# A change to a kernel

A Trainium2 kernel in raw Bass. Each change is traced through the code before it is run; then its result is given, and at the end why.

## The inputs

From the reference program:

~~~python
D_MODEL = 2048
BATCH = 1
SEQ = 256
DEPTH = 1
CHUNK = 64
QBLOCK = 128
EPS = 1e-6
MLA_HEADS = 8
MLA_NOPE = 128
MLA_ROPE = 64
MLA_V = 128
MLA_QK = MLA_NOPE + MLA_ROPE
Q_LORA = 512
KV_LORA = 256
ROPE_THETA = 10000.0
DSA_HEADS = 8
DSA_HD = 128
IDX_HEADS = 16
IDX_HD = 64
DSA_TOPK = 256
REL_BUCKETS = 32
REL_MAX_DIST = 128
PEER_HEADS = 8
PEER_NKEYS = 128
PEER_EXPERTS = PEER_NKEYS * PEER_NKEYS
PEER_DKEY = 256
PEER_TOPK = 16
MIX_WIDTH = MLA_HEADS * MLA_V + DSA_HEADS * DSA_HD
IN_SPLITS = (Q_LORA, KV_LORA, MLA_ROPE,
             DSA_HEADS * DSA_HD, DSA_HEADS * DSA_HD, DSA_HEADS * DSA_HD,
             IDX_HEADS * IDX_HD, IDX_HD, IDX_HEADS)
IN_WIDTH = sum(IN_SPLITS)
IN_OFFSETS = tuple(int(o) for o in np.cumsum(IN_SPLITS)[:-1])
kernel_name = "hybrid_mla_dsa_peer_block"
_drawn_inputs = setup_inputs
def setup_inputs(seed: int = 0) -> dict:
    key = jax.random.key(seed)
    ks = jax.random.split(key, 20)
    f32 = jnp.float32
    def nrm(k, shape, scale):
        return jax.random.normal(k, shape, f32) * scale
    def gain(k, shape):
        return 1.0 + 0.01 * jax.random.normal(k, shape, f32)
    return {
        "x": nrm(ks[0], (BATCH, SEQ, D_MODEL), 1.0),
        "g_attn": gain(ks[1], (DEPTH, D_MODEL)),
        "w_in": nrm(ks[2], (DEPTH, D_MODEL, IN_WIDTH), D_MODEL ** -0.5),
        "g_cq": gain(ks[3], (DEPTH, Q_LORA)),
        "g_ckv": gain(ks[4], (DEPTH, KV_LORA)),
        "w_uq": nrm(ks[5], (DEPTH, Q_LORA, MLA_HEADS * MLA_QK), Q_LORA ** -0.5),
        "w_ukv": nrm(ks[6], (DEPTH, KV_LORA, MLA_HEADS * (MLA_NOPE + MLA_V)), KV_LORA ** -0.5),
        "g_mla_q": gain(ks[7], (DEPTH, MLA_QK)),
        "g_mla_k": gain(ks[8], (DEPTH, MLA_QK)),
        "g_dsa_q": gain(ks[9], (DEPTH, DSA_HD)),
        "g_dsa_k": gain(ks[10], (DEPTH, DSA_HD)),
        "rel_bias": nrm(ks[11], (REL_BUCKETS, DSA_HEADS), 0.5),
        "w_o": nrm(ks[12], (DEPTH, MIX_WIDTH, D_MODEL), MIX_WIDTH ** -0.5),
        "g_ffn": gain(ks[13], (DEPTH, D_MODEL)),
        "w_pq": nrm(ks[14], (DEPTH, D_MODEL, PEER_HEADS * PEER_DKEY), D_MODEL ** -0.5),
        "sub_keys": nrm(ks[15], (DEPTH, PEER_HEADS, 2, PEER_NKEYS, PEER_DKEY // 2), (PEER_DKEY // 2) ** -0.5),
        "u_tab": nrm(ks[16], (DEPTH, PEER_EXPERTS, D_MODEL), D_MODEL ** -0.5),
        "v_tab": nrm(ks[17], (DEPTH, PEER_EXPERTS, D_MODEL), PEER_HEADS ** -0.5),
    }
def setup_inputs(seed=0):
    import zlib
    import numpy as np
    out = dict(_drawn_inputs(seed))
    spreads = {}
    factors = {'g_cq': 8.0,
     'g_ckv': 7.848,
     'g_mla_q': 8.0,
     'g_mla_k': 8.0,
     'g_dsa_q': 41.918,
     'g_dsa_k': 42.111,
     'g_ffn': 24.16,
     'rel_bias': 6.302}
    for name, (base, spread) in spreads.items():
        noise = np.random.default_rng([zlib.crc32(name.encode()), seed]).standard_normal(out[name].shape)
        drawn = base * np.exp(spread * noise) if base else spread * noise
        out[name] = __import__('jax').numpy.asarray(drawn.astype(out[name].dtype))
    for name, factor in factors.items():
        out[name] = (out[name] * factor).astype(out[name].dtype)
    return out
~~~

## The kernel

This version passes the check below. Parts that the changes do not touch are left out, as marked.

~~~python
import math
from contextlib import ExitStack
import concourse.bass as bass
import numpy as np
from concourse import mybir
def build_block(nc, io):
    F32 = mybir.dt.float32
    F32R = mybir.dt.float32r
    U32 = mybir.dt.uint32
    BF16 = mybir.dt.bfloat16
    ALU = mybir.AluOpType
    ACT = mybir.ActivationFunctionType
    AX = mybir.AxisListType.X
    ds = bass.ds
    P = 128
    SEQ, D = io["x"].shape
    TT = SEQ // P
    KD = D // P
    IN_W = io["w_in"].shape[1]
    QL, CKV, ROPE = 512, 256, 64
    NH, NOPE, HD = 8, 128, 128
# ... lines 22 to 24 left out
    TOPK, NKEY = 16, 128
# ... lines 26 to 36 left out
    SKEW = 16
    PIECE = UNIT // 2
    NRAW, NPART = 4, 4
    N_IN = -(-IN_W // 512)
    LAST_W = IN_W - 512 * (N_IN - 1)
    U_IN, U_WO, U_PQ = 8 * N_IN, 8 * (D // 512), 2 * 16
    NX = 4
    HOT = 4 * 3 * P
# ... lines 45 to 49 left out
    N_DN = SEQ - P
# ... lines 51 to 53 left out
    FIRST_G = NKEY - 2 * N_GRP
    V_FULL = 6
    SKIP, LAST_ROW = 32768.0, NKEY * NKEY - 1
    assert N_DN == P and N_DN % 4 == 0 and FIRST_G % 4 == 0
    with ExitStack() as ctx:
        def sb(name, shape, dt=F32):
            return ctx.enter_context(nc.sbuf_tensor(name, shape, dt))
        def sem(name):
            return ctx.enter_context(nc.semaphore(name))
        with ExitStack() as split_ctx:
            def split_sb(name, shape):
                return split_ctx.enter_context(nc.sbuf_tensor(name, shape, F32R))
            hT_hi = split_sb("hT_hi", [P, KD, SEQ])
# ... lines 67 to 73 stand in the diff
        acts = sb("acts", [P, NKEY * SEQ])
        early = sb("early", [P, HOT + 2 * N_DN])
        gate_hi = sb("gate_hi", [P, N_DN], F32R)
        gate_low = sb("gate_low", [P, 4 * P])
        raw_all = sb("raw", [P, NRAW * UNIT])
        raw = [raw_all[:, UNIT * i:UNIT * i + UNIT] for i in range(NRAW)]
        ident = sb("ident", [P, P])
        iota = sb("iota", [P, P])
        eps = sb("eps", [P, 1])
        gains = sb("gains", [P, 2 * KD + 10])
        slotT = sb("slotT", [P, 3, N_DN])
        sel = sb("sel", [P, 3 * N_PICK])
        stat = sb("stat", [P, 288])
# ... lines 87 to 93 stand in the diff
        rope_gain = early[:, 1408:1536].rearrange("p (f c) -> p f c", f=2)
        diag, ones = early[:, 0:P], early[:, P:2 * P]
        rs_row = early[:, 1280:1280 + N_DN]
        krot = early[:, 0:512]
        gelu_buf = [early[:, HOT + N_DN * i:HOT + N_DN * i + N_DN] for i in range(2)]
        def region(at, n):
            return acts[:, at:at + n]
        proj = [region(b * IN_W, IN_W) for b in range(TT)]
        A_WU = TT * IN_W
        w_uq = region(A_WU, 6144).rearrange("p (k n) -> p k n", k=4)
        w_ukv = region(A_WU + 6144, 4096).rearrange("p (k n) -> p k n", k=2)
        head_view = lambda at, n=8: region(at, n * SEQ).rearrange("p (h t) -> p h t", h=n)
        qTn, qTr, kTn = head_view(A_WU), head_view(A_WU + 2048), head_view(A_WU + 4096)
        kTr = head_view(A_WU + 6144, 4)
        qiT = head_view(A_WU + 7168)
        kiT = head_view(A_WU + 9216, 2)
        A_KV = A_WU + 10240
        kv = [region(A_KV + 2048 * b, 2048) for b in range(TT)]
        A_BIAS = A_KV + 4096
        xT = region(A_KV, KD * SEQ).rearrange("p (k t) -> p k t", k=KD)
        bias = [region(A_BIAS + 2048 * b, 2048).rearrange("p (h s) -> p h s", h=NH) for b in range(TT)]
# ... lines 115 to 121 stand in the diff
        rope_tmp = [proj[0][:, 256 * i:256 * i + 256] for i in range(3)] + [proj[1][:, 0:256], proj[1][:, 256:320]]
        relu_buf = [proj[i][:, 0:512] for i in range(2)]
        work = [region(A_WU + 9728 + 256 * b, 256) for b in range(TT)]
        y_first = qiT
        logit = [proj[0][:, O_QI + 512 * i:O_QI + 512 * i + 512] for i in range(2)]
        probT = [proj[1][:, O_QI + 512 * i:O_QI + 512 * i + 512] for i in range(2)]
        A_VEC = A_BIAS + 1024
        xs = [region(D * b, D) for b in range(TT)]
        xn = [region(TT * D + D * b, D) for b in range(TT)]
        A_HF = NKEY * N_DN
        A_HS = A_HF + KD * N_DN
# ... lines 133 to 136 left out
        A_TK = NKEY * SEQ - HOT
        assert A_LIST + 4 * NKEY <= A_TK
        hF = region(A_HF, KD * N_DN).rearrange("p (k t) -> p k t", k=KD)
        hs = region(A_HS, D)
        acc = region(A_ACC, D)
        row = [region(A_ROW + D * i, D) for i in range(2)] + [late[:, (2 + i) * D:(3 + i) * D] for i in range(4)]
        row += [region(A_SCORE + D * i, D) for i in range(2)]
        A_X2 = 5 * D
        assert A_X2 >= TT * IN_W
        x2 = [acc, region(A_X2, D)]
        x2n = [region(A_HF + D * b, D) for b in range(TT)]
        qr = [early[:, 256:512], early[:, 1024:1280], early[:, 1408:1664], gate_low[:, 0:SEQ]]
        A_SUBK = A_X2 + D
        subk = region(A_SUBK, 16 * NKEY).rearrange("p (c n) -> p c n", c=16)
# ... lines 151 to 162 left out
        slot = region(A_SLOT, 3 * SEQ).rearrange("p (f s) -> p f s", f=3)
        h_score = region(A_TK + 768, 256).rearrange("p (f n) -> p f n", f=2)
        cand = region(A_TK + 1024, 256)
        pick = early[:, 512:1024].rearrange("p (f k j) -> p f k j", f=2, k=TOPK)
        pair16 = lambda at: region(A_TK + 1280 + at, 32).rearrange("p (f j) -> p f j", f=2)
        top_v, top_iu, top_i, c_digit_u, c_digit = pair16(0), pair16(32).bitcast(U32), pair16(64), pair16(96).bitcast(U32), pair16(128)
        c_v, c_iu = region(A_TK + 1440, 16), region(A_TK + 1456, 16).bitcast(U32)
        gate_sum = region(A_TK + 1472, 32).rearrange("p (f j) -> p f j", f=2)
        hot0 = [at[:, 0:8 * P].rearrange("p (t f n) -> p t f n", t=4, f=2) for at in (hot_a, hot_b)]
        hot1 = [at[:, 8 * P:HOT].rearrange("p (t n) -> p t n", t=4) for at in (hot_a, hot_b)]
        gate_part = [gate_hi[:, :].bitcast(F32), slotT[:, 2, :]]
        assert A_TK <= NKEY * SEQ - HOT
        def gate_sums(par):
            return ps[:, 4 + 2 * par:6 + 2 * par, :].rearrange("p b (t f e) -> p (b t) f e", t=2, f=2)
        acts_c = [region(N_DN * c, N_DN) for c in range(NKEY)]
        acts_e = region(0, NKEY * N_DN).rearrange("p (e t) -> p e t", t=N_DN)
        x_rest, o_rest = region(0, D), region(D, D)
# ... lines 180 to 184 left out
        j_max, j_nmax = stat[:, 144:176], stat[:, 176:208]
        j_sum, j_rec = stat[:, 208:240], stat[:, 240:272]
        top8 = stat[:, 272:280]
        ss_part = stat[:, 272:280].rearrange("p (b n) -> p b n", b=TT)
        carrier, table_warm = stat[:, 280:281], stat[:, 281:282]
        raw_ready = [sem(f"raw_ready{i}") for i in range(NRAW)]
# ... lines 191 to 197 stand in the diff
        xT_mm, hThi_done, hTlo_done = sem("xT_mm"), sem("hThi_done"), sem("hTlo_done")
        proj_done, c_root, cn_done = sem("proj_done"), sem("c_root"), sem("cn_done")
        side_mm, side_done = sem("side_mm"), sem("side_done")
        sq_done, ss_done, h_root, tok_ready, acc_done = sem("sq_done"), sem("ss_done"), sem("h_root"), sem("tok_ready"), sem("acc_done")
        first_hi, first_lo = sem("first_hi"), sem("first_lo")
        logit_mm, logit_done, exp_done, prob_done = sem("logit_mm"), sem("logit_done"), sem("exp_done"), sem("prob_done")
        pT_mm, pT_done, y_mm, yhi_done, ylo_done = sem("pT_mm"), sem("pT_done"), sem("y_mm"), sem("yhi_done"), sem("ylo_done")
        qr_done, score_mm, score_done = sem("qr_done"), sem("score_mm"), sem("score_done")
        head_step, slot_ready, cexp_done, slot_done = sem("head_step"), sem("slot_ready"), sem("cexp_done"), sem("slot_done")
        slotT_mm, slotT_done, ones_set, applied = sem("slotT_mm"), sem("slotT_done"), sem("ones_set"), sem("applied")
        gelu_done, hot_eq, hot_done, gate_mm, low_out, gated = sem("gelu_done"), sem("hot_eq"), sem("hot_done"), sem("gate_mm"), sem("low_out"), sem("gated")
        unit_in = [sem(f"unit_in{i}") for i in range(V_FULL)]
        first_in = [sem(f"first_in{i}") for i in range(N_FIRST)]
        value_in = [sem(f"value_in{i}") for i in range(V_FULL)]
        row_in = [sem(f"row_in{i}") for i in range(NROW)]
        unit_used, row_used = sem("unit_used"), sem("row_used")
        hF_done, rs_mm, rs_row_done, hF_raw, gain_row_in, hs_ready, idx_ready = sem("hF_done"), sem("rs_mm"), sem("rs_row_done"), sem("hF_raw"), sem("gain_row_in"), sem("hs_ready"), sem("idx_ready")
        hs_moved = sem("hs_moved")
        warm_set, gsp_ready, a_done, value_ready = sem("warm_set"), sem("gsp_ready"), sem("a_done"), sem("value_ready")
        expert_in, used_done, unit_ready = sem("expert_in"), sem("used_done"), sem("unit_ready")
        bank_mm, rows_out = sem("bank_mm"), sem("rows_out")
        out_ready, out_sent = sem("out_ready"), sem("out_sent")
        dve_chain, act_chain = sem("dve_chain"), sem("act_chain")
# ... lines 221 to 223 left out
        def head_blocks(src, off, g):
            return [src[:, off + 128 * (4 * g + i):off + 128 * (4 * g + i) + 128] for i in range(4)]
        def nope_blocks(src, g):
# ... lines 227 to 229 left out
        LATENT_T = {2: (0, 1, 2, 3), 3: (4, 5)}
        UP_AT = 4
# ... lines 232 to 266 left out
        SIDE_UP = 6
        SIDE_T = SIDE_UP + 14
        N_EARLY = sum(g[0] < DOTS_AT for g in groups)
        SIDE_DOT = SIDE_T + N_EARLY
        SIDE_T2 = SIDE_DOT + DOTS
        SIDE_END = SIDE_T2 + len(groups) - N_EARLY
        def side_bank(x):
            return 4 + x % 4
# ... lines 275 to 281 left out
        ROWS = [("u", n) for n in range(U_FIRST)]
# ... lines 283 to 286 left out
        ROWS_U = 88
# ... lines 288 to 295 left out
        UNIT_GROUPS = [(V_FULL, 22), (22, 64), (64, NKEY)]
# ... lines 297 to 308 left out
        def _(sp):
            def load(u, j, src):
                if not (isinstance(u, int) and u < NRAW):
                    sp.wait_ge(lo_done, u * 2 - 2 * (NRAW - 1))
                dst = raw[j % NRAW][:, 0:src.free_size()]
                if len(src.shape) == 3:
                    dst = dst.rearrange("p (k n) -> p k n", k=src.shape[1])
                sp.dma_start(dst, src).then_inc(raw_ready[j % NRAW], 16)
# ... lines 317 to 322 left out
            sp.dma_start(ident[:, :], io["ident"]).then_inc(const_in, 16)
            sp.dma_start(eps[:, :], io["eps"]).then_inc(const_in, 16)
# ... lines 325 to 357 left out
            sp.wait_ge(xT_mm, KD)
# ... lines 359 to 363 left out
            sp.wait_ge(piece_used, 2 * B_U)
# ... lines 365 to 372 left out
            for u in (0, 2):
                sp.wait_ge(unit_used, NKEY + u + 1 - NRING)
                v_unit(u)
            sp.wait_ge(unit_used, NKEY)
# ... lines 377 to 381 left out
            for n in range(4):
                sp.wait_ge(unit_used, NKEY + 24 + 16 * n)
                cols = slice(512 * n, 512 * n + 512)
                sp.dma_start(x_rest[:, cols], io["x2_scratch"][:, cols]).then_inc(x2_back, 16)
            for n in range(4):
                sp.wait_ge(out_ready, n + 1)
                cols = slice(n * 512, n * 512 + 512)
                sp.dma_start(io["out"][P:SEQ, cols], o_rest[:, cols]).then_inc(out_sent, 16)
# ... lines 390 to 393 left out
        def _(pool):
            pool.dma_start(acts[0:32, A_BIAS:A_BIAS + 512], io["bucket_hot"]).then_inc(hot_in, 16)
            pool.dma_start(acts[0:32, A_BIAS + 512:A_BIAS + 520], io["rel_bias"]).then_inc(hot_in, 16)
            pool.wait_ge(piece_used, 1)
            pool.dma_start(iota[:, :], io["iota"]).then_inc(mask_in, 16)
            pool.dma_start(early[:, 1280:1408], io["rope_tab"]).then_inc(mask_in, 16)
            pool.dma_start(early[:, 512:1024], io["chunk_mask"]).then_inc(mask_in, 16)
            pool.dma_start(early[:, 1408:1536], io["rope_gain"].to_broadcast([P, 128])).then_inc(mask_in, 16)
            x_cols, x_rows = acts[:, 0:TT * D].rearrange("p (b d) -> p b d", b=TT), io["x"].rearrange("(b p) d -> p b d", p=P)
            for n in range(NX):
                pool.wait_ge(piece_used, 2 * n + 2)
                cols = slice(n * XW, n * XW + XW)
                pool.dma_start(x_cols[:, :, cols], x_rows[:, :, cols]).then_inc(x_in[n], 16)
# ... lines 407 to 415 stand in the diff
                for p in range(0, P, SKEW):
                    first = SEQ - 1 - b * P - p
                    src = bass.AP(io["bias_scratch"].tensor, first, [[511, SKEW], [512 * SKEW, NH], [1, SEQ]])
                    pool.dma_start(bias[b][p:p + SKEW], src).then_inc(bias_in, 16)
            pool.wait_ge(y_mm, 8)
            for b in range(TT):
# ... lines 422 to 428 left out
            def gather(r):
# ... lines 430 to 432 left out
                if r == R_FRONT:
                    pool.wait_ge(piece_used, 2 * B_U)
# ... lines 435 to 450 left out
            pool.memset(region(A_ONES, NKEY * N_DN - A_ONES), 1.0).then_inc(ones_set, 1)
            gathers(R_FRONT + 18, ROWS_U)
            done = ROWS_U
            for u in range(V_FULL, NKEY):
# ... lines 455 to 457 left out
                pool.wait_ge(unit_used, NKEY + u + 1 - V_FULL)
                pool.indirect_dma_start(ring[u % V_FULL], None, io["v_tab"], bass.IndirectOffsetOnAxis(ap=unit_rows[:, u:u + 1], axis=0),
                                        bounds_check=LAST_ROW, oob_is_err=False).then_inc(value_in[u % V_FULL], 16)
                end = ROWS_U + (len(ROWS) - ROWS_U) * (u + 1 - V_FULL) // (NKEY + 1 - V_FULL)
                end = min(end, len(ROWS))
# ... lines 463 to 466 left out
        def _(act):
# ... lines 468 to 473 left out
            def split_hi(u, j, w=PIECE):
                act.wait_ge(raw_ready[j % NRAW], (u - j % NRAW) * (16 // NRAW) + 16)
                for half in range(2):
                    if not (isinstance(u, int) and 2 * u + half < NPART):
                        act.wait_ge(piece_used, u * 2 + (half + 1 - NPART))
                    nc.scalar.activation(whi[(2 * j + half) % NPART][:, 0:w], raw[j % NRAW][:, half * w:half * w + w], ACT.Copy).then_inc(hi_done, 1)
            def norm_square(nth, xs, junk_to, b, n):
# ... lines 481 to 484 left out
                cols = slice(n * XW, n * XW + XW)
# ... lines 486 to 489 left out
            def norm_hi(nth, gain, k):
# ... lines 491 to 494 left out
                nc.scalar.activation(hT_hi[:, k, :], norm_chunk(nth, k), ACT.Copy,
                                     scale=gains[:, gain + k:gain + k + 1]).then_inc(hThi_done, 1)
            def proj_out(pos):
                n = W_IN_ORDER[pos]
                act.wait_ge(piece_used, 16 * pos + 16)
                for b in range(TT):
                    ins = nc.scalar.activation(proj[b][:, n * 512:n * 512 + width(n)], ps[:, 2 * (pos % 2) + b, 0:width(n)], ACT.Copy,
                                               scale=rs_x[:, b:b + 1])
                ins.then_inc(proj_done, 1)
# ... lines 504 to 509 stand in the diff
                if squares_so_far[0]:
                    act.wait_ge(sq_done, squares_so_far[0])
                squares_so_far[0] += 1
                nc.scalar.activation(junk[:, 0:src.free_size()], src, ACT.Square, accum_out=ss_h[:, b, kind, h:h + 1]).then_inc(sq_done, 1)
            def exps(j):
                S = P * (JOBS[j][2] + 1)
# ... lines 516 to 521 left out
            def probT_out(j):
# ... lines 523 to 526 left out
                nc.scalar.activation(probT[j % 2][:, 0:2 * S], ps[:, 6, 0:2 * S], ACT.Copy).then_inc(pT_done, 1)
            def y_out(j):
                g, pr, b = JOBS[j]
                act.wait_ge(y_mm, j + 1)
                t = slice(b * P, b * P + P)
                dst = hT_hi[:, NH + 2 * pr:NH + 2 * pr + 2, t] if g else y_first[:, 2 * pr:2 * pr + 2, t]
                nc.scalar.activation(dst, ps[:, 7, 0:256].rearrange("p (h t) -> p h t", h=2), ACT.Copy).then_inc(yhi_done, 1)
            act.dma_start(xT[:, 0:2, :], io["xT"][:, 0:2, :]).then_inc(xT_in[0], 16)
            act.dma_start(gains[:, :], io["gains"]).then_inc(gain_in, 16)
            act.wait_ge(warm_set, 1)
            nc.scalar.activation(table_warm, carrier, ACT.Copy)
            act.wait_ge(gain_in, 16)
            for k in range(2):
                norm_hi(0, G_ATTN, k)
            for u in range(16):
                split_hi(u, u)
                for k in range(2 * u + 2, min(2 * u + 4, KD)):
# ... lines 544 to 549 stand in the diff
                if u == 13:
                    act.wait_ge(rs_ready, 1)
# ... lines 552 to 557 stand in the diff
                        nc.scalar.activation(hT_hi[:, k, :], y_first[:, k, :], ACT.Copy).then_inc(first_hi, 1)
                if s % 8 == 1 and s < 8 * (N_IN - 1):
                    proj_out(s // 8 + 1)
                if s == 1:
                    act.wait_ge(proj_done, 2)
                    act.wait_ge(vec_ready, 1)
                    squares = []
                    for b in range(TT):
                        squares.append(nc.scalar.activation(ps[:, 4 + 2 * b, :], proj[b][:, O_CQ:O_CQ + QL], ACT.Square, accum_out=ss_c[:, b:b + 1]))
                        squares.append(nc.scalar.activation(ps[:, 5 + 2 * b, 0:CKV], proj[b][:, O_CKV:O_CKV + CKV], ACT.Square, accum_out=ss_c[:, 2 + b:3 + b]))
                        squares.append(nc.scalar.activation(junk[:, ROPE * b:ROPE * b + ROPE], proj[b][:, O_KR:O_KR + ROPE], ACT.Square, accum_out=ss_kr[:, b:b + 1]))
                    link(*squares)
# ... lines 570 to 576 stand in the diff
                    b, n = g // 7, g % 7
                    dst = qm[b][:, n * 512:n * 512 + 512] if n < 3 else kv[b][:, (n - 3) * 512:(n - 3) * 512 + 512]
                    side_out(SIDE_UP + g, dst, ps[:, side_bank(SIDE_UP + g), :])
                if s in SQ_FIRST:
                    b, kind, h0 = SQ_FIRST[s]
                    act.wait_ge(side_done, SIDE_UP + 7 * b + (3, 7)[kind])
                    for h in range(h0, h0 + 4):
# ... lines 584 to 588 left out
                for x, (at, srcs, dst, gain) in enumerate(groups):
                    if at == s - 1:
                        side = SIDE_T + x if x < N_EARLY else SIDE_T2 + x - N_EARLY
                        side_out(side, dst, ps[:, side_bank(side), 0:128 * len(srcs)].rearrange("p (h t) -> p h t", t=P),
                                 scale=1.0 if gain is None else gains[:, gain:gain + 1])
                for c in range(2 * (s - 1 - DOTS_AT), 2 * (s - 1 - DOTS_AT) + 2):
                    if 0 <= c < DOTS:
# ... lines 596 to 598 left out
                        side_out(SIDE_DOT + c, relu_buf[c % 2][:, 0:2 * S], ps[:, side_bank(SIDE_DOT + c), 0:2 * S], ACT.Relu, ID ** -0.5)
                if s in SQ_NEEDED:
                    act.wait_ge(proj_done, SQ_NEEDED[s])
                for b, kind, h in SQ_SECOND.get(s, ()):
# ... lines 603 to 635 left out
            def queries_out(c):
                act.wait_ge(piece_used, 2 * (B_PQ + PQ_UNITS.index((c, 1))) + 2)
                if c >= 4:
                    act.wait_ge(score_mm, TT * (c // 2 - 1))
                nc.scalar.activation(qr[c % 4], ps[:, c % 2, 0:SEQ], ACT.Copy).then_inc(qr_done, 1)
            def scores_out(hp):
                for b in range(TT):
                    g = TT * hp + b
                    act.wait_ge(score_mm, g + 1)
                    nc.scalar.activation(score[b][:, 2 * hp:2 * hp + 2, :], ps[:, 2 + g % 4, 0:2 * P].rearrange("p (c n) -> p c n", c=2),
                                         ACT.Copy, scale=rs_x[:, b:b + 1]).then_inc(score_done, 1)
# ... lines 647 to 658 left out
            def gelu(c):
                act.wait_ge(unit_used, c + 1)
                dst = acts_c[c]
                if c >= FIRST_G:
                    dst = gelu_buf[c % 2]
                    if c >= FIRST_G + 2:
                        act.wait_ge(applied, c - FIRST_G - 1)
                nc.scalar.activation(dst, ps[:, c % 4, 0:N_DN], ACT.Gelu).then_inc(gelu_done, 1)
            def hot_scale(g):
                act.wait_ge(hot_eq, g + 1)
                hot = hot0[g % 2]
                for k in range(4):
                    t = 4 * g + k
                    nc.scalar.activation(hot[:, k, 0, :], hot[:, k, 1, :].bitcast(F32), ACT.Copy, scale=gate_part[0][:, t:t + 1]).then_inc(hot_done, 1)
                act.wait_ge(hot_done, 8 * g + 4)
                for k in range(4):
                    t = 4 * g + k
                    nc.scalar.activation(hot[:, k, 1, :], hot[:, k, 1, :].bitcast(F32), ACT.Copy, scale=gate_part[1][:, t:t + 1]).then_inc(hot_done, 1)
            def gate_low_out(g):
# ... lines 678 to 680 left out
                nc.scalar.activation(gate_low[:, :].rearrange("p (t e) -> p t e", t=4), gate_sums(g % 2)[:, :, 1, :], ACT.Copy).then_inc(low_out, 1)
# ... lines 682 to 687 left out
            def odd_unit(c):
                act.wait_ge(unit_used, c + 1 - NRING)
                src = io["u_tab"] if c < NKEY else io["v_tab"]
                act.dma_start(ring[c % NRING], src[c % NKEY * P:c % NKEY * P + P, :]).then_inc(unit_in[c % NRING], 16)
# ... lines 692 to 705 left out
            def units_used(first, end):
                for u in range(first, end):
                    if u >= V_FULL + 12:
                        act.wait_ge(used_done, u - V_FULL - 11)
                    at = P * (u % 12)
                    nc.scalar.activation(early[:, at:at + P], acts_c[u], ACT.Abs, accum_out=used_sum[:, u:u + 1]).then_inc(used_done, 1)
            act.wait_ge(gelu_done, NKEY)
            for n in range(4):
                nc.scalar.activation(ps[:, n, :], hs[:, 512 * n:512 * n + 512], ACT.Copy).then_inc(hs_moved, 1)
            act.wait_ge(applied, NKEY - FIRST_G)
# ... lines 716 to 721 left out
            for n in range(4):
                act.wait_ge(rows_out, n + 1)
                cols = slice(512 * n, 512 * n + 512)
                act.dma_start(io["out"][0:P, cols], acc[:, cols]).then_inc(out_sent, 16)
        @block.vector
        def _(dve):
# ... lines 728 to 737 left out
            def split_lo_half(u, j, half, w=PIECE):
                dve.wait_ge(hi_done, u * 2 + (half + 1))
                slot_no = (2 * j + half) % NPART
                V.tensor_tensor(wlo[slot_no][:, 0:w], raw[j % NRAW][:, half * w:half * w + w], whi[slot_no][:, 0:w].bitcast(F32),
                                ALU.subtract).then_inc(lo_done, 1)
            def norm_sum(nth):
                dve.wait_ge(x_sq, 2 * NX * (nth + 1))
                V.tensor_reduce(ss_x, ss_part, AX, ALU.add).then_inc(x_sum, 1)
            def norm_reciprocal(nth):
                dve.wait_ge(x_root, nth + 1)
                V.reciprocal(rs_x, rs_x).then_inc(rs_ready, 1)
            def norm_lo(nth, gain, k):
# ... lines 750 to 755 stand in the diff
                norm_lo(0, G_ATTN, k)
            for u in range(16):
# ... lines 758 to 763 stand in the diff
                if u == 11:
# ... lines 765 to 770 stand in the diff
            half = ROPE // 2
            TURNS = ((0, 0), (1, 1), (0, 1), (1, 0))
            def rope_products(b):
                q = qm_h[b][:, :, NOPE:QK]
                k = proj[b][:, O_KR:O_KR + ROPE]
                link(V.tensor_tensor(q, q, rope_gain[:, 0, :].unsqueeze(1).to_broadcast([P, NH, ROPE]), ALU.mult),
                     V.tensor_tensor(k, k, rope_gain[:, 1, :], ALU.mult))
                link(*[V.tensor_tensor(tmp[i], q[:, :, part * half:part * half + half],
                                       rope_tab[:, f, b, :].unsqueeze(1).to_broadcast([P, NH, half]), ALU.mult) for i, (part, f) in enumerate(TURNS)])
            def rotated_queries(b):
                qp = qpad.rearrange("p (a r d) -> p a r d", r=2, d=128)
                ops = []
                for r in range(2):
                    t4 = [t.rearrange("p (a r) c -> p a r c", r=2)[:, :, r, :] for t in tmp]
                    ops.append(V.tensor_tensor(qp[:, :, r, r * ROPE:r * ROPE + half], t4[0], t4[1], ALU.subtract))
                    ops.append(V.tensor_tensor(qp[:, :, r, r * ROPE + half:r * ROPE + ROPE], t4[2], t4[3], ALU.add))
                link(*ops)
            def rotated_keys(b):
                k, kt, rot = proj[b][:, O_KR:O_KR + ROPE], rope_tmp[0], rope_tmp[4]
                link(*[V.tensor_tensor(kt[:, i * half:i * half + half], k[:, part * half:part * half + half], rope_tab[:, f, b, :], ALU.mult)
                       for i, (part, f) in enumerate(TURNS)])
                link(V.tensor_tensor(rot[:, 0:half], kt[:, 0:half], kt[:, half:2 * half], ALU.subtract),
                     V.tensor_tensor(rot[:, half:ROPE], kt[:, 2 * half:3 * half], kt[:, 3 * half:4 * half], ALU.add))
                V.tensor_tensor(krot.rearrange("p (h d) -> p h d", h=NH), rot.unsqueeze(1).to_broadcast([P, NH, ROPE]), per_head(b, 1, ROPE), ALU.mult).then_inc(tok_ready, 1)
            def score_keys(c):
# ... lines 796 to 798 left out
                dve.wait_ge(side_done, SIDE_DOT + c + 1)
# ... lines 800 to 817 left out
            def logits(j):
# ... lines 819 to 824 left out
                for hh in range(2):
                    h = 2 * pr + hh
                    add = bias[b][:, h, 0:S] if g else chunk_mask[:, b, 0:S]
                    ops.append(V.scalar_tensor_tensor(logit[j % 2][:, hh * S:hh * S + S], ps[:, 4 + j % 2, hh * S:hh * S + S],
                                                      rs_h[:, b, 2 * g, h:h + 1], add, ALU.mult, ALU.add))
                link(*ops)
                V.tensor_reduce(j_nmax[:, 2 * j:2 * j + 2], logit[j % 2][:, 0:2 * S].rearrange("p (h s) -> p h s", h=2), AX, ALU.max, negate=True).then_inc(logit_done, 1)
            def normalise(j):
# ... lines 833 to 835 left out
                for hh in range(2):
                    part = logit[j % 2][:, hh * S:hh * S + S]
                    ins = V.tensor_scalar(part, part, j_rec[:, 2 * j + hh:2 * j + hh + 1], None, ALU.mult)
                ins.then_inc(prob_done, 1)
            def y_lo(j):
# ... lines 841 to 843 left out
                V.tensor_tensor(hT_lo[:, k:k + 2, b * P:b * P + P], ps[:, 7, 0:256].rearrange("p (h t) -> p h t", h=2),
                                hT_hi[:, k:k + 2, b * P:b * P + P].bitcast(F32), ALU.subtract).then_inc(ylo_done, 1)
            def residual(i):
                n = i % 4
                if i == 0:
                    dve.wait_ge(x_back, 16 * TT)
                elif i >= 4:
                    dve.wait_ge(x2_done, 2 * (n + 1))
                dve.wait_ge(piece_used, 2 * B_WO + 8 * i + 8)
                for b in range(TT):
                    cols = x2[b][:, n * 512:n * 512 + 512]
# ... lines 855 to 860 stand in the diff
                        V.tensor_tensor(hT_lo[:, k, :], y_first[:, k, :], hT_hi[:, k, :].bitcast(F32), ALU.subtract).then_inc(first_lo, 1)
                if s == 2:
                    dve.wait_ge(c_root, 2)
                    link(V.reciprocal(rs_c, rs_c))
                    for b in range(TT):
                        V.tensor_scalar(proj[b][:, O_CQ:O_CQ + QL], proj[b][:, O_CQ:O_CQ + QL], rs_c[:, b:b + 1], None, ALU.mult).then_inc(cn_done, 1)
                        V.tensor_scalar(proj[b][:, O_CKV:O_CKV + CKV], proj[b][:, O_CKV:O_CKV + CKV], rs_c[:, 2 + b:3 + b], None, ALU.mult).then_inc(cn_done, 1)
                if s == 4:
                    dve.wait_ge(mask_in, 64)
                for b in range(TT):
# ... lines 871 to 873 left out
                    if s == ROOT_AT[b] + 1:
                        dve.wait_ge(h_root, b + 1)
                        link(V.reciprocal(rs_h[:, b, 0:2, :], rs_h[:, b, 0:2, :]))
                        link(V.tensor_scalar(rs_h[:, b, 0, :], rs_h[:, b, 0, :], QK ** -0.5, None, ALU.mult))
                        kn = kv_h[b][:, :, 0:NOPE]
                        V.tensor_tensor(kn, kn, per_head(b, 1, NOPE), ALU.mult).then_inc(tok_ready, 1)
                    if s == ROPE_AT[b]:
                        rope_products(b)
                    if s == QPAD_AT[b]:
                        if b == 0:
                            dve.wait_ge(side_mm, SIDE_UP + 14)
# ... lines 885 to 918 left out
                if s in (ROOT2_AT, ROOT2_AT + 1):
                    b = s - ROOT2_AT
                    kd = proj[b][:, O_KD:O_VD].rearrange("p (h d) -> p h d", h=NH)
                    V.tensor_tensor(kd, kd, per_head(b, 3, HD), ALU.mult).then_inc(tok_ready, 1)
# ... lines 923 to 954 left out
            V.tensor_scalar(diag, ident[:, :], rs_x[:, 1:2], None, ALU.mult).then_inc(diag_done, 1)
# ... lines 956 to 963 left out
            for k in range(0, KD, 4):
                V.tensor_tensor(hF[:, k:k + 4, :], hF[:, k:k + 4, :], rs_row.unsqueeze(1).to_broadcast([P, 4, N_DN]), ALU.mult).then_inc(hF_done, 1)
# ... lines 966 to 970 left out
            def top_k(b, hp, between=lambda: None):
# ... lines 972 to 1010 left out
                V.tensor_scalar(slot[:, 2, to:to + TOPK], c_v, c_v[:, 0:1], None, ALU.subtract).then_inc(slot_ready, 1)
                dve.wait_ge(slot_ready, i + 1)
            rows_done = [0]
            def next_row(count=1, moved=False):
                for r in range(rows_done[0], rows_done[0] + count):
# ... lines 1016 to 1020 left out
                    else:
                        dve.wait_ge(row_used, r)
                        if r == V_ROW[1]:
                            for q in range(4):
                                cols = slice(512 * q, 512 * q + 512)
                                V.scalar_tensor_tensor(acc[:, cols], row[BUF[r]][:, cols], w_sp[:, n:n + 1], held[:, cols], ALU.mult, ALU.add).then_inc(rows_out, 1)
                        else:
                            V.scalar_tensor_tensor(held, row[BUF[r]], w_sp[:, n:n + 1], acc if r == V_ROW[0] else held, ALU.mult, ALU.add).then_inc(row_used, 1)
# ... lines 1029 to 1035 left out
            def list_units(k):
                first, end = UNIT_GROUPS[k]
                dve.wait_ge(expert_in, 16)
                dve.wait_ge(used_done, end - V_FULL)
                link(V.tensor_scalar(used_sum[:, first:end], used_sum[:, first:end], 0.0, SKIP, ALU.is_equal, ALU.mult))
                V.tensor_tensor(unit_rows[:, first:end], used_sum[:, first:end], expert_no[:, first:end], ALU.add).then_inc(unit_ready, 1)
# ... lines 1042 to 1046 left out
            def row_numbers(h):
                cols = slice(TOPK * h, TOPK * h + TOPK)
                V.scalar_tensor_tensor(idx[:, cols], slot[:, 0, cols], float(NKEY), slot[:, 1, cols], ALU.mult, ALU.add).then_inc(idx_ready, 1)
# ... lines 1050 to 1055 left out
            V.scalar_tensor_tensor(hs, x2[0], rs_x[:, 0:1], row[1], ALU.mult, ALU.mult).then_inc(hs_ready, 1)
# ... lines 1057 to 1080 left out
            def gate(g):
# ... lines 1082 to 1091 left out
                V.tensor_tensor(a, a, low, ALU.mult).then_inc(gated, 1)
                gates_made[0] += 1
            def apply(c):
# ... lines 1095 to 1099 left out
                V.tensor_tensor(acts_c[c], acts_c[c], gelu_buf[c % 2], ALU.mult).then_inc(applied, 1)
# ... lines 1101 to 1106 left out
            V.tensor_tensor(gates, gates, gate_sum[:, 1, :].unsqueeze(2).to_broadcast([P, TT * NH, TOPK]), ALU.mult).then_inc(slot_done, 1)
# ... lines 1108 to 1155 left out
            for b in range(KD // 4):
                dve.wait_ge(bank_mm, b + 1)
                cols = slice(512 * b, 512 * b + 512)
                V.tensor_tensor(o_rest[:, cols], out_bank(b), x_rest[:, cols], ALU.add).then_inc(out_ready, 1)
        @block.tensor
        def _(pe):
            mm = nc.tensor.matmul
            def norm_transpose(k):
                if k >= NT:
                    pe.wait_ge(hTlo_done, KD + k + 1 - NT)
# ... lines 1166 to 1172 left out
            def tall_unit(u, j, k0, par, w, start, stop):
                for kk in range(2):
# ... lines 1175 to 1177 left out
                    t = [slice(b * P, b * P + P) for b in range(TT)]
                    for b in range(TT):
                        mm(out[b], hT_hi[:, k, t[b]], whi[part][:, 0:w], start=start and kk == 0, stop=False)
                    for b in range(TT):
                        mm(out[b], hT_lo[:, k, t[b]], whi[part][:, 0:w], start=False, stop=False)
                    pe.wait_ge(lo_done, u * 2 + (kk + 1))
                    for b in range(TT):
                        ins = mm(out[b], hT_hi[:, k, t[b]], wlo[part][:, 0:w], start=False, stop=stop and kk == 1)
                    ins.then_inc(piece_used, 1)
# ... lines 1187 to 1203 stand in the diff
                S = P * (b + 1)
                bank = side_turn(SIDE_DOT + c)
                if c == 0:
                    pe.wait_ge(side_done, SIDE_DOT)
                for r in range(2):
                    ins = mm(ps[:, bank, r * S:r * S + S], qiT[:, pr, b * P:b * P + P], kiT[:, r, 0:S], start=True, stop=True)
                ins.then_inc(side_mm, 1)
            def products(j):
                g, pr, b = JOBS[j]
                S = P * (b + 1)
                t = slice(b * P, b * P + P)
                if j in (0, 8):
                    pe.wait_ge(side_done, SIDE_END if j else SIDE_T2)
                else:
                    pe.wait_ge(logit_done, max(j - 1, 1))
                for hh in range(2):
                    h = 2 * pr + hh
                    out = ps[:, 4 + j % 2, hh * S:hh * S + S]
                    if g == 0:
                        mm(out, qTn[:, h, t], kTn[:, h, 0:S], start=True, stop=False)
                        ins = mm(out, qTr[:, h, t], kTr[:, pr, 0:S], start=False, stop=True)
                    else:
                        ins = mm(out, qdT[:, h, t], kdT[:, h, 0:S], start=True, stop=True)
# ... lines 1227 to 1253 left out
            for j in range(8):
                pe.wait_ge(hTlo_done, 2 * j + 2)
                tall_unit(j, j, 2 * j, 0, 512, j == 0, j == 7)
            pe.wait_ge(hot_in, 32)
            mm(ps[0:8, 7, :], acts[0:32, A_BIAS + 512:A_BIAS + 520], acts[0:32, A_BIAS:A_BIAS + 512], start=True, stop=True).then_inc(vec_mm, 1)
            for j in range(8):
                tall_unit(8 + j, j, 2 * j, 1, 512, j == 0, j == 7)
            pe.wait_ge(const_in, 32)
            for s in range(SLOTS):
# ... lines 1263 to 1278 left out
                for k in LATENT_T.get(s, ()):
                    bank = side_turn(k)
# ... lines 1281 to 1286 left out
                for x, (at, srcs, dst, gain) in enumerate(groups):
                    if at == s:
# ... lines 1289 to 1293 left out
                        bank = side_turn(side)
# ... lines 1295 to 1316 left out
            def wide_piece(pair, r, half):
                piece = 8 * pair + 2 * r + half
                c, part = PQ_UNITS[4 * pair + r]
                out = ps[:, c % 2, 0:SEQ]
                pe.wait_ge(hi_done, 2 * B_PQ + piece + 1)
# ... lines 1322 to 1326 left out
                pe.wait_ge(lo_done, 2 * B_PQ + piece + 1)
# ... lines 1328 to 1330 left out
                ins.then_inc(piece_used, 1)
            def spread_rs():
                pe.wait_ge(diag_done, 1)
                mm(ps[:, 6, 0:P], ones, diag, start=True, stop=True).then_inc(rs_mm, 1)
# ... lines 1335 to 1345 left out
            for pair in range(NH):
                for r in range(4):
                    if pair and r < 2:
                        pe.wait_ge(qr_done, 2 * pair + r - 1)
                    for half in range(2):
                        if not pair:
                            pe.wait_ge(hTlo_done, KD + 8 * (r // 2) + 4 * half + 4)
# ... lines 1353 to 1383 left out
            def gate_group(g, par, first):
# ... lines 1385 to 1387 left out
                for k in range(4):
                    at = 2 * P * (k % 2)
# ... lines 1390 to 1409 left out
            def v_chunk(i, q, first=False, last=False):
                if isinstance(i, int) and i == 0:
                    pe.wait_ge(unit_in[q], 16 * (NKEY // NRING - (q < NRING - 1)) if q < NRING else 16)
# ... lines 1413 to 1421 left out
            pe.wait_ge(applied, NKEY - FIRST_G)
# ... lines 1423 to 1451 left out
def kernel(**inputs):
# ... lines 1453 to 1473 left out
    io = {n[3:]: nc.dram_tensor(n, v.shape, _mybir.dt.from_np(v.dtype), kind="ExternalInput").ap() for n, v in arrays.items()}
    io["out"] = nc.dram_tensor("out_0", (seq, d), f32, kind="ExternalOutput").ap()
    io["x2_scratch"] = nc.dram_tensor("x2_scratch", (128, d), f32, kind="Internal").ap()
    io["bias_scratch"] = nc.dram_tensor("bias_scratch", (8, 16, 512), f32, kind="Internal").ap()
# ... lines 1478 to 1480 left out
~~~

## The check

Each version is built for the chip and then run in the instruction-level simulator with its race detector on. The run must end, and the outputs must be finite and agree with the reference within bounds. A version can fail by a data race, a semaphore race, a deadlock, NaN or inf, wrong values, a read of memory that it has not written, or a refusal by the build. The simulator fills memory that was never written with NaN and refuses most reads of bytes that still belong to an earlier tile.

## Change 1, to the kernel above

~~~diff
--- before.py
+++ after.py
@@ -67,7 +67,16 @@
             hT_lo = split_sb("hT_lo", [P, KD, SEQ])
             whi = [split_sb(f"w_hi{i}", [P, PIECE]) for i in range(NPART)]
             wlo = [split_sb(f"w_lo{i}", [P, PIECE]) for i in range(NPART)]
-            over_acts = split_sb("over_acts", [P, NKEY * SEQ - HOT])
+            at_acts = 2 * IN_W + 10240
+            OVER = [(1024, 2560), (IN_W + 1024, 2560), (2 * IN_W, 10240), (at_acts + 2048, 2048), (at_acts + 4096, 1024), (at_acts + 5632, 2560), (at_acts + 9728, 1024)]
+            over = []
+            end = 0
+            for first, size in OVER:
+                if first > end:
+                    split_sb(f"over_rest{end}", [P, first - end])
+                over.append(split_sb(f"over{first}", [P, size]))
+                end = first + size
+            split_sb("over_rest", [P, NKEY * SEQ - HOT - end])
             hot_b = split_sb("hot_b", [P, HOT])
             hot_a = split_sb("hot_a", [P, HOT])
         late = sb("late", [P, 2 * KD * SEQ + 2 * NPART * PIECE])
@@ -87,7 +96,7 @@
         junk = gate_low[:, 0:96].bitcast(BF16)
         ps = ctx.enter_context(nc.psum_tensor("ps", [P, 8, 512], F32))
         G_ATTN, G_FFN, G_CQ, G_CKV, G_MQ, G_MK, G_DQ, G_DK = 0, KD, 2 * KD, 2 * KD + 4, 2 * KD + 6, 2 * KD + 7, 2 * KD + 8, 2 * KD + 9
-        ckvT = early[:, 0:512].rearrange("p (k t) -> p k t", k=2)
+        ckv_hi = hot_a[:, 0:512].rearrange("p (k t) -> p k t", k=2)
         chunk_mask = early[:, 512:1024].rearrange("p (b s) -> p b s", b=TT)
         kpad = early[:, 1024:1280].rearrange("p (r d) -> p r d", r=2)
         rope_tab = early[:, 1280:1408].rearrange("p (f b c) -> p f b c", f=2, b=TT)
@@ -115,7 +124,26 @@
         A_QM = A_BIAS + 4096
         qm = [region(A_QM + 1536 * b, 1536) for b in range(TT)]
         A_TAIL = A_QM + 3072
-        cqT = region(A_TAIL, 1024).rearrange("p (k t) -> p k t", k=4)
+        cq_hi = hot_b[:, A_TAIL - NKEY * SEQ + HOT:A_TAIL - NKEY * SEQ + HOT + 1024].rearrange("p (k t) -> p k t", k=4)
+        AT_KV, AT_B1, AT_B2, AT_P0, AT_P1, AT_Q1 = A_KV + 2048, A_BIAS, A_BIAS + 1536, 1024, IN_W + 1024, A_QM + 1536
+        cq_lo = [over[3][:, 1024 + SEQ * k:1024 + SEQ * k + SEQ] for k in range(4)]
+        ckv_lo = [over[4][:, 512 + SEQ * k:512 + SEQ * k + SEQ] for k in range(2)]
+        UP_HI_AT = [[AT_Q1, AT_Q1 + 512, AT_KV], [AT_KV + 512, AT_P1, AT_P1 + 512], [AT_P1 + 1024, AT_P1 + 1536, AT_P1 + 2048], [AT_P0, AT_P0 + 512, AT_B1],
+                    [AT_B2 + 512 * n for n in range(4)], [AT_B2 + 2048, AT_P0 + 1024, AT_P0 + 1536, AT_P0 + 2048]]
+        def up_at(i, n):
+            return A_WU + 1536 * i + 512 * n if i < 4 else A_WU + 6144 + 2048 * (i - 4) + 512 * n
+        def up_raw(i, n):
+            return region(up_at(i, n), 512)
+        def over_region(at, n):
+            k = max(k for k in range(len(OVER)) if OVER[k][0] <= at)
+            return over[k][:, at - OVER[k][0]:at - OVER[k][0] + n]
+        def up_lo(i, n):
+            return over_region(up_at(i, n), 512)
+        def up_hi(i, n):
+            return over_region(UP_HI_AT[i][n], 512)
+        UP_SPLIT_AT = {10: [(0, 0)], 11: [(0, 1)], 12: [(0, 2)], 14: [(1, 0), (1, 1)], 15: [(1, 2), (2, 0)], 16: [(2, 1), (2, 2)], 18: [(3, 0), (3, 1)], 19: [(3, 2)],
+                       20: [(4, 0), (5, 0)], 21: [(4, 1), (5, 1)], 22: [(4, 2), (5, 2)], 23: [(4, 3), (5, 3)]}
+        UP_ORDER = [piece for u in sorted(UP_SPLIT_AT) for piece in UP_SPLIT_AT[u]]
         qpad = region(A_TAIL, 1024)
         qdT, kdT = head_view(A_QM), head_view(A_QM + 2048)
         assert A_TAIL + 1024 <= NKEY * SEQ
@@ -191,7 +219,9 @@
         hi_done, lo_done, piece_used = sem("hi_done"), sem("lo_done"), sem("piece_used")
         xT_in = [sem(f"xT_in{i}") for i in range(KD // 2)]
         x_in = [sem(f"x_in{i}") for i in range(NX)]
-        const_in, gain_in, mask_in, wu_in = sem("const_in"), sem("gain_in"), sem("mask_in"), sem("wu_in")
+        const_in, gain_in, mask_in = sem("const_in"), sem("gain_in"), sem("mask_in")
+        wu_in = [sem(f"wu_in{i}") for i in range(6)]
+        up_hi_done, up_lo_done, latent_lo = sem("up_hi_done"), sem("up_lo_done"), sem("latent_lo")
         hot_in, vec_mm, vec_ready, vec_out, bias_in = sem("hot_in"), sem("vec_mm"), sem("vec_ready"), sem("vec_out"), sem("bias_in")
         x_back, subk_in, x2_done, x2_stored, x2_back = sem("x_back"), sem("subk_in"), sem("x2_done"), sem("x2_stored"), sem("x2_back")
         x_sq, x_sum, x_root, rs_ready, diag_done = sem("x_sq"), sem("x_sum"), sem("x_root"), sem("rs_ready"), sem("diag_done")
@@ -407,9 +437,9 @@
             for i in range(6):
                 pool.wait_ge(piece_used, 10 + 4 * i)
                 dst, src, k = (w_uq, io["w_uq"], i) if i < 4 else (w_ukv, io["w_ukv"], i - 4)
-                pool.dma_start(dst[:, k, :], src[k * P:k * P + P, :]).then_inc(wu_in, 16)
+                pool.dma_start(dst[:, k, :], src[k * P:k * P + P, :]).then_inc(wu_in[i], 16)
             pool.wait_ge(vec_ready, 1)
-            pool.wait_ge(piece_used, 48)
+            pool.wait_ge(piece_used, 2 * (16 + UP_AT + 14) + 4)
             pool.dma_start(io["bias_scratch"], acts[0:8, A_VEC:A_VEC + 512].unsqueeze(1).to_broadcast([8, SKEW, 512])).then_inc(vec_out, 16)
             pool.wait_ge(vec_out, 16)
             for b in range(TT):
@@ -504,6 +534,15 @@
             def side_out(x, dst, src, func=ACT.Copy, scale=1.0):
                 act.wait_ge(side_mm, x + 1)
                 nc.scalar.activation(dst, src, func, scale=scale).then_inc(side_done, 1)
+            def up_split_hi(u):
+                for i, n in UP_SPLIT_AT.get(u, ()):
+                    if n == 0 or i == 5:
+                        act.wait_ge(wu_in[i], 16)
+                    if (i, n) == (0, 0):
+                        act.wait_ge(hTlo_done, KD)
+                    if (i, n) == (3, 2):
+                        act.wait_ge(vec_mm, 1)
+                    nc.scalar.activation(up_hi(i, n), up_raw(i, n), ACT.Copy).then_inc(up_hi_done, 1)
             squares_so_far = [0]
             def sum_squares(b, kind, h):
                 src = (qm_h[b][:, h, :], kv_h[b][:, h, 0:NOPE], proj[b][:, O_QD + h * HD:O_QD + h * HD + HD], proj[b][:, O_KD + h * HD:O_KD + h * HD + HD])[kind]
@@ -544,6 +583,7 @@
                     norm_hi(0, G_ATTN, k)
                 if 4 <= u < 4 + NX * TT:
                     norm_square(0, xs, xn, u % TT, (u - 4) // TT)
+                up_split_hi(u)
                 if u == 12:
                     act.wait_ge(const_in, 32)
                     norm_root(0)
@@ -552,6 +592,7 @@
                     proj_out(0)
             for s in range(SLOTS):
                 split_hi(16 + s, s, width(W_IN_ORDER[s // 8 + 2]) if s < 8 * (N_IN - 2) else PIECE)
+                up_split_hi(16 + s)
                 if s in FIRST_AT:
                     for k in range(2 * FIRST_AT.index(s), 2 * FIRST_AT.index(s) + 2):
                         act.wait_ge(piece_used, 16 * (N_IN - 1) + k + 1)
@@ -570,7 +611,7 @@
                     nc.scalar.activation(rs_c[:, 0:2], ss_c[:, 0:2], ACT.Sqrt, bias=eps[:, :], scale=1.0 / QL).then_inc(c_root, 1)
                     nc.scalar.activation(rs_c[:, 2:4], ss_c[:, 2:4], ACT.Sqrt, bias=eps[:, :], scale=1.0 / CKV).then_inc(c_root, 1)
                 for k in LATENT_T.get(s - 1, ()):
-                    dst, gain = (cqT[:, k, :], G_CQ + k) if k < 4 else (ckvT[:, k - 4, :], G_CKV + k - 4)
+                    dst, gain = (cq_hi[:, k, :], G_CQ + k) if k < 4 else (ckv_hi[:, k - 4, :], G_CKV + k - 4)
                     side_out(k, dst, ps[:, side_bank(k), 0:SEQ], scale=gains[:, gain:gain + 1])
                 if 0 <= s - 1 - UP_AT < 14:
                     g = s - 1 - UP_AT
@@ -750,6 +791,10 @@
                 dve.wait_ge(hThi_done, nth * KD + k + 1)
                 V.scalar_tensor_tensor(hT_lo[:, k, :], norm_chunk(nth, k), gains[:, gain + k:gain + k + 1],
                                        hT_hi[:, k, :].bitcast(F32), ALU.mult, ALU.subtract).then_inc(hTlo_done, 1)
+            def up_split_lo(u):
+                for i, n in UP_SPLIT_AT.get(u, ()):
+                    dve.wait_ge(up_hi_done, UP_ORDER.index((i, n)) + 1)
+                    V.tensor_tensor(up_lo(i, n), up_raw(i, n), up_hi(i, n).bitcast(F32), ALU.subtract).then_inc(up_lo_done, 1)
             V.memset(carrier, 0.0).then_inc(warm_set, 1)
             V.memset(kpad, 0.0).then_inc(warm_set, 1)
             for k in range(2):
@@ -758,6 +803,7 @@
                 split_lo(u, u)
                 for k in range(2 * u + 2, min(2 * u + 4, KD)):
                     norm_lo(0, G_ATTN, k)
+                up_split_lo(u)
                 if u == 9:
                     dve.wait_ge(vec_mm, 1)
                     V.tensor_copy(acts[0:8, A_VEC:A_VEC + 512], ps[0:8, 7, :]).then_inc(vec_ready, 1)
@@ -765,6 +811,10 @@
                     norm_sum(0)
                 if u == 12:
                     norm_reciprocal(0)
+            def latent_low(k):
+                hi, lo, gain = (cq_hi[:, k, :], cq_lo[k], G_CQ + k) if k < 4 else (ckv_hi[:, k - 4, :], ckv_lo[k - 4], G_CKV + k - 4)
+                dve.wait_ge(side_done, k + 1)
+                V.scalar_tensor_tensor(lo, ps[:, side_bank(k), 0:SEQ], gains[:, gain:gain + 1], hi.bitcast(F32), ALU.mult, ALU.subtract).then_inc(latent_lo, 1)
             def per_head(b, kind, n):
                 return rs_h[:, b, kind, :].unsqueeze(2).to_broadcast([P, NH, n])
             tmp = [rope_tmp[i].rearrange("p (h c) -> p h c", h=NH) for i in range(4)]
@@ -855,6 +905,9 @@
                     V.tensor_tensor(cols, ps[:, 2 * (i % 2) + b, :], cols, ALU.add).then_inc(x2_done, 1)
             for s in range(SLOTS):
                 split_lo(16 + s, s, width(W_IN_ORDER[s // 8 + 2]) if s < 8 * (N_IN - 2) else PIECE)
+                for k in LATENT_T.get(s - 1, ()):
+                    latent_low(k)
+                up_split_lo(16 + s)
                 if s in FIRST_AT:
                     for k in range(2 * FIRST_AT.index(s), 2 * FIRST_AT.index(s) + 2):
                         dve.wait_ge(first_hi, k + 1)
@@ -1187,17 +1240,23 @@
             def side_turn(x):
                 if x >= 4:
                     pe.wait_ge(side_done, x - 3)
+                if 4 <= x < SIDE_UP:
+                    pe.wait_ge(latent_lo, x - 3)
                 return side_bank(x)
             def up_projection(g):
                 b, n = g // 7, g % 7
                 bank = side_turn(SIDE_UP + g)
                 if g == 0:
-                    pe.wait_ge(wu_in, 96)
-                if n in (0, 3):
-                    pe.wait_ge(side_done, SIDE_UP)
-                src, w, ks = (cqT, w_uq[:, :, n * 512:n * 512 + 512], 4) if n < 3 else (ckvT, w_ukv[:, :, (n - 3) * 512:(n - 3) * 512 + 512], 2)
+                    pe.wait_ge(latent_lo, SIDE_UP)
+                t = slice(b * P, b * P + P)
+                hi, lo, first, ks, m = (cq_hi, cq_lo, 0, 4, n) if n < 3 else (ckv_hi, ckv_lo, 4, 2, n - 3)
+                if b == 0:
+                    pe.wait_ge(up_lo_done, UP_ORDER.index((first + ks - 1, m)) + 1)
+                out = ps[:, bank, :]
                 for k in range(ks):
-                    ins = mm(ps[:, bank, :], src[:, k, b * P:b * P + P], w[:, k, :], start=k == 0, stop=k == ks - 1)
+                    mm(out, hi[:, k, t], up_hi(first + k, m), start=k == 0, stop=False)
+                    mm(out, lo[k][:, t], up_hi(first + k, m), start=False, stop=False)
+                    ins = mm(out, hi[:, k, t], up_lo(first + k, m), start=False, stop=k == ks - 1)
                 ins.then_inc(side_mm, 1)
             def indexer_dots(c):
                 b, pr = c // (IH // 2), c % (IH // 2)
~~~

### Trace

**1. Hunks in order.**
- H1: `over_acts` becomes seven F32R tensors `over[0..6]` plus fillers, aliasing `acts`.
- H2: `ckvT` (in `early`) becomes `ckv_hi = hot_a[:, 0:512]`.
- H3: `cq_hi` in `hot_b`; `cq_lo`, `ckv_lo`, `up_raw/hi/lo`, `UP_SPLIT_AT`, `UP_ORDER`.
- H4: `wu_in[0..5]`, `up_hi_done`, `up_lo_done`, `latent_lo`.
- H5: weight DMAs increment `wu_in[i]`; the bias wait goes from 48 to 72.
- H6–H8: ScalarE `up_split_hi` and its two calls.
- H9: the latent `side_out` writes `cq_hi`, `ckv_hi`.
- H10–H13: VectorE `up_split_lo`, `latent_low` and calls; `latent_low` reads PSUM banks 4–7.
- H14: `side_turn` gains a `latent_lo` wait; `up_projection` issues three F32R matmuls per k; the `wu_in` and `side_done` waits are dropped.

**2. Layout.** IN_W = 512+256+64+4·1024+64+16 = 5008. A_WU=10016, A_KV=20256, A_BIAS=24352, A_VEC=25376, A_QM=28448, A_TAIL=31520, `acts` = 32768. OVER covers [1024,3584), [6032,8592), [10016,20256), [22304,24352), [24352,25376), [25888,28448), [29984,31008). The last filler ends at 31232, the old total, so space is unchanged. `hot_b` overlays `acts` 31232 onward, `hot_a` overlays `early[0:1536)`. `cq_hi` = `hot_b[288:1312]` = acts 31520..32544, the old `cqT` bytes; `ckv_hi` is the old `ckvT` bytes.

**3. Do new regions overlap each other?** `cq_lo` is 23328..24352, `ckv_lo` 24864..25376. Hi pieces: (0,0) 29984, (0,1) 30496, (0,2) 22304, (1,0) 22816; (1,1)..(2,2) 6032..8592; (3,0) 1024, (3,1) 1536, (3,2) 24352; (4,0..3) 25888..27936; (5,0) 27936, (5,1..3) 2048..3584. All disjoint, all inside one `over` tensor, and `A_VEC` (25376..25888) is skipped. Every piece read in `up_projection` (18 in `UP_ORDER`) has a writer under the same name.

**4. Earlier tenants.** `xT` is 20256..24352, chunk k at 20256+256k; (0,2), (1,0) overwrite chunks 8–11, `cq_lo` chunks 12–15. `act.wait_ge(hTlo_done, KD)` at (0,0) covers VectorE's reads, each behind `hThi_done`. `cq_lo` is written by VectorE behind `side_done`, which ScalarE raises after that wait.
(3,2) overwrites `bucket_hot` at 24352; `act.wait_ge(vec_mm, 1)` closes it. `ckv_lo` overwrites `rel_bias` at 24864; VectorE waited `vec_mm` at u=9.
`xs` is 0..4096, `xn` (junk of `norm_square`) 4096..8192, used at u=4..11. (1,1) lands in `xn[0]`/`xn[1]` at u=14, (3,0) in `xs[0]` at u=18. `x_sq` ≥ 8 gates `norm_sum`, then `x_root`, `rs_ready`, and ScalarE waits `rs_ready` at u=13: ordered, though `norm_root`'s body is left out.

**5. Weight DMAs.** Piece i is issued after `piece_used` ≥ 10+4i: 10,14,…,30. (0,0) at u=10 needs unit 4 done; (5,0) at u=20 needs unit 14. Both precede, so no cycle. The wait `n == 0 or i == 5` meets every i at its first piece. Each semaphore has one DMA. VectorE's `up_lo` overwrites `up_raw` in place, behind `up_hi_done` index+1, a single-producer in-order count.

**6. Do hi pieces collide with `proj`?** P0 and P1 are columns 1024..3584 of `proj[0]`, `proj[1]`, blocks n=2..6. With N_IN=10, `proj_out(pos)` runs at u=13, s=1, 9, 17, 25…. `W_IN_ORDER` is left out. Blocks 0 and 1 are needed at s=1 (`O_CQ`, `O_CKV`, `O_KR` < 832, `proj_done` ≥ 2), so positions 0, 1 are blocks {0,1}. `proj_out(2)` runs at s=9 and `proj_out(3)` at s=17; the up-projections run, by ScalarE's `g = s - 1 - UP_AT`, at s=4..17. If position 2 were a block in 2..6, s=9 would clobber live hi pieces. The span is exactly five blocks wide and leaves 7, 8, 9 (indexer columns, needed early for `indexer_dots`) free, consistent with 2 and 3 coming from those. The deciding line is unseen. `proj_out(4)` at s=25 follows ScalarE's `side_mm` wait for g=13 at s=18.

**7. Outputs over inputs.** `side_out` for g=b·7+n writes `qm[b]`/`kv[b]`. `qm[0]` 28448..29984 and `kv[0]` 20256..22304 hold no piece. `qm[1]` starts 29984: g=7 writes (0,0)'s bytes, last read by g=7's own matmuls, behind `side_mm`. g=8 writes (0,1), read by g=8. g=9 writes 31008..31520, free. `kv[1]`: g=10 overwrites (0,2), last read at g=9; g=11 (1,0), last read g=7; g=12, 13 overwrite `cq_lo`, last read g=9 by TensorE, and read by nothing later. `qTn…` over the lo pieces come from groups after `SIDE_T`, behind later `side_mm` counts; matmuls complete in order per the Trainium skill, "TensorE: Matmul & The Clock Gate".

**8. Bias.** The DMAs fill 24352..28448, over (3,2), `ckv_lo`, (4,*), (5,0). The wait is 2·(16+4+14)+4 = 72: second piece of unit 35, slot s=19. TensorE issued g=13 at s=17, so its completion precedes. Later pool work is only delayed; consumers of `bias_in` are left out, but DSA jobs come at the end of the input projection.

**9. `up_lo_done` waits.** g=0 (s=4): (3,0) is index 7, wait 8, made at u=18. g=2: (3,2), wait 10. g=3 (s=7): (5,0) index 11, wait 12, covering (4,0). g=6 (s=10): wait 18, made at u=23 (s=7). The earlier k of each n lie earlier in the order. No cycle.

**10. PSUM banks against `latent_low`.** Transposes x=0..5 use banks 4,5,6,7,4,5. `latent_low(k)` waits `side_done` k+1, so it never shares a bank with ScalarE's copy. x=4 waits `latent_lo` 1, x=5 waits 2. x=6 (g=0, bank 6) waits `latent_lo` 6 after `side_turn`, before any matmul; this covers banks 6, 7, 4, 5 for x=6..9. It also implies `side_done` ≥ 6, replacing the removed wait. Cycle test: TensorE at s=3 waits `latent_lo` 1; VectorE makes it at s=3 after `split_lo(19)`, needing `hi_done` from `split_hi(19)`, which waits `piece_used` ≥ 35, 36 (unit 17). ScalarE's `side_out(0..3)` at s=3 needs `side_mm` from s=2. At g=0 (s=4), `latent_low(4,5)` needs `split_hi(20)`, waiting on unit 18, and x=4, 5 from s=3. All earlier on TensorE.

**11. Legality.** Each matmul has both operands F32R, written by engines through F32R tensors, with output 512 columns in one bank, `start` only on the first. `latent_low` has one PSUM tensor input. Some of the `over` bytes were DMA-written under `acts`, but the names TensorE reads are engine-written. Eight semaphores are added; a rough count of the printed ones gives about 135, under 256, though the builder's usable number is not stated. ScalarE writes to `whi` and hi pieces touch different bytes.

**12. Weighing.** No fault follows from the printed lines. The riskiest new access is the hi pieces parked in `proj` columns 1024..3584, closed only by the unseen `W_IN_ORDER`; next is the bias DMA, closed by `pool.wait_ge(piece_used, 2 * (16 + UP_AT + 14) + 4)`. Forecast: it passes.

Verdict before the run: it passes the check (chance of passing: 62 in 100).

### Result

The version passed the check.

## Why change 1 passed

A near version read memory that it had not written, or went out of bounds:

~~~text
RuntimeError: Attempt to read data for sbuf tensor over_acts (id: 16) accessed memory that's potentially conflicting with
  - acts (line 60, 
~~~

From that version to this one (the hunks that bear on the fault; 2 others are left out):

~~~diff
--- before.py
+++ after.py
@@ -126,8 +135,11 @@
         def up_raw(i, n):
             return region(up_at(i, n), 512)
+        def over_region(at, n):
+            k = max(k for k in range(len(OVER)) if OVER[k][0] <= at)
+            return over[k][:, at - OVER[k][0]:at - OVER[k][0] + n]
         def up_lo(i, n):
-            return over_acts[:, up_at(i, n):up_at(i, n) + 512]
+            return over_region(up_at(i, n), 512)
         def up_hi(i, n):
-            return over_acts[:, UP_HI_AT[i][n]:UP_HI_AT[i][n] + 512]
+            return over_region(UP_HI_AT[i][n], 512)
         UP_SPLIT_AT = {10: [(0, 0)], 11: [(0, 1)], 12: [(0, 2)], 14: [(1, 0), (1, 1)], 15: [(1, 2), (2, 0)], 16: [(2, 1), (2, 2)], 18: [(3, 0), (3, 1)], 19: [(3, 2)],
                        20: [(4, 0), (5, 0)], 21: [(4, 1), (5, 1)], 22: [(4, 2), (5, 2)], 23: [(4, 3), (5, 3)]}
@@ -531,5 +543,5 @@
                     if (i, n) == (3, 2):
                         act.wait_ge(vec_mm, 1)
-                    nc.scalar.activation(region(UP_HI_AT[i][n], 512).bitcast(F32R), up_raw(i, n), ACT.Copy).then_inc(up_hi_done, 1)
+                    nc.scalar.activation(up_hi(i, n), up_raw(i, n), ACT.Copy).then_inc(up_hi_done, 1)
             squares_so_far = [0]
             def sum_squares(b, kind, h):
@@ -783,5 +795,5 @@
                 for i, n in UP_SPLIT_AT.get(u, ()):
                     dve.wait_ge(up_hi_done, UP_ORDER.index((i, n)) + 1)
-                    V.tensor_tensor(up_raw(i, n).bitcast(F32R), up_raw(i, n), region(UP_HI_AT[i][n], 512), ALU.subtract).then_inc(up_lo_done, 1)
+                    V.tensor_tensor(up_lo(i, n), up_raw(i, n), up_hi(i, n).bitcast(F32), ALU.subtract).then_inc(up_lo_done, 1)
             V.memset(carrier, 0.0).then_inc(warm_set, 1)
             V.memset(kpad, 0.0).then_inc(warm_set, 1)
~~~

The weak place is the naming of the split weight pieces. `over[0..6]` alias `acts`, and TensorE reads all 20 pieces through `up_hi` and `up_lo`, which resolve through `over_region`. The deciding rule comes from the check and the message: the simulator refuses most reads of bytes that still belong to another tensor. Two lines satisfy it: `nc.scalar.activation(up_hi(i, n), up_raw(i, n), ACT.Copy)` and `V.tensor_tensor(up_lo(i, n), up_raw(i, n), up_hi(i, n).bitcast(F32), ALU.subtract)`. Each piece is written under the name it is later read by. `up_raw` is read under `acts`, where the DMA wrote it, no later than the instruction that overwrites it with `up_lo`.

The near version wrote the same addresses as `region(UP_HI_AT[i][n], 512).bitcast(F32R)` and `up_raw(i, n).bitcast(F32R)`, both views of `acts`, while `up_hi` and `up_lo` read `over_acts`. That is the pair in the message: a read of `over_acts` "potentially conflicting with" `acts`. The message names no instruction; the read is likely the first matmul of `up_projection(0)`, on `up_hi(0, 0)` at column 29984. In the hunks shown, the address expressions and the `up_hi_done` wait are the same in both versions, so the refusal likely concerns the simulator's ownership record and not the data; on the chip neither version was run. The repair also replaced `over_acts` by the tensors `over[0..6]`; the runs do not show whether that split was needed besides the change of the written names.

The trace in hindsight. Steps 3 and 11 decided it: each piece has "a writer under the same name".

False steps:
- Step 3, "18 in `UP_ORDER`": there are 4·3 + 2·4 = 20.
- Step 9, "(3,0) is index 7, wait 8": index 9, wait 10. "(3,2), wait 10": 12. "(5,0) index 11, wait 12": index 13, wait 14. "g=6 … wait 18": 20. The producing u values and the no-cycle finding stand.

Step 6 rested on the left-out `W_IN_ORDER`, step 4 on `norm_root`'s body, step 8 on a guess about the `bias_in` consumers, steps 6 and 8 to 10 on TensorE's unprinted slot loop, step 11 on a rough semaphore count. The pass settles these, the orderings for the simulator only.

To carry over. When a change reads SBUF bytes through a tensor that aliases another one, check for every piece that its last writer used the tensor the reader names; a `.bitcast` view of the other tensor at the same address was refused here.
